# A change to a kernel

A Trainium2 kernel in Tile. Each change is traced through the code before it is run; then its result is given, and at the end why.

## The inputs

From the reference program:

~~~python
D_MODEL = 1024
BATCH = 1
SEQ = 512
DEPTH = 2
D_PLE = 256
D_LRU = 3 * D_MODEL // 4
D_RET = 3 * D_MODEL // 4
D_SGU = D_MODEL // 2
D_MIX = D_LRU + D_RET + D_SGU
LRU_BLOCKS = 8
LRU_BLOCK_DIM = D_LRU // LRU_BLOCKS
CONV_WIDTH = 4
LRU_C = 8.0
RET_HEADS = 6
RET_HEAD_DIM = D_RET // RET_HEADS
RET_CHUNK = 128
ROPE_BASE = 10000.0
SGU_GROUPS = 4
SGU_GROUP_DIM = D_SGU // SGU_GROUPS
SGU_CHUNK = 128
D_IN = 2 * D_LRU + 4 * D_RET + 3 * D_SGU
EPS = 1e-6
_first_inputs = first_inputs
_narrow_inputs = first_inputs
DEPTH_2 = 1
GRID_W = 64
CTX_LEN = 256
HEAD_DIM = 128
N_Q_HEADS = 4
N_KV_HEADS = 2
Q_PER_KV = N_Q_HEADS // N_KV_HEADS
ATTN_WIDTH = N_Q_HEADS * HEAD_DIM
KV_WIDTH = N_KV_HEADS * HEAD_DIM
AXIS_DIM = HEAD_DIM // 2
ROPE_THETA = 10000.0
Q_BLOCK = 128
CONV_WIDTH_2 = D_MODEL - ATTN_WIDTH
CONV_K = 3
MIX_WIDTH = ATTN_WIDTH + CONV_WIDTH_2
Q_END = ATTN_WIDTH
K_END = Q_END + KV_WIDTH
KV_END = K_END + KV_WIDTH
CB_END = KV_END + CONV_WIDTH_2
N_EXPERTS = 32
def setup_inputs(seed=0):
    out = dict(first_inputs(seed))
    for name, value in second_inputs(seed + 1).items():
        if name != "x":
            out[name + "_2"] = value
    return out
def setup_inputs(seed=0):
    import zlib
    import numpy as np
    out = dict(_drawn_inputs(seed))
    spreads = {}
    factors = {'lru_b_a': 4.919,
     'lru_b_x': 2.79,
     'g_norm2_2': 3.917,
     'g_q_2': 2.812,
     'b_router_2': 4.48,
     'b_gate_up_2': 6.141,
     'b_down_2': 22.208}
    for name, (base, spread) in spreads.items():
        noise = np.random.default_rng([zlib.crc32(name.encode()), seed]).standard_normal(out[name].shape)
        drawn = base * np.exp(spread * noise) if base else spread * noise
        out[name] = __import__('jax').numpy.asarray(drawn.astype(out[name].dtype))
    for name, factor in factors.items():
        out[name] = (out[name] * factor).astype(out[name].dtype)
    return out
~~~

## The kernel

This version passes the check below. Parts that the changes do not touch are left out, as marked.

~~~python
import math
from contextlib import ExitStack, contextmanager
import numpy as np
import concourse.bass as bass
import concourse.tile as tile
from concourse import mybir
from concourse._compat import with_exitstack
F32 = mybir.dt.float32
F32R = mybir.dt.float32r
I32 = mybir.dt.int32
U32 = mybir.dt.uint32
AF = mybir.ActivationFunctionType
OP = mybir.AluOpType
PSUM = bass.MemoryType.PSUM
DRAM = bass.MemoryType.DRAM
EPS = 1e-6
T = 512
D = 1024
DC = 8
CAP = 128
NW = 16
ORDER = [(0, 0), (1, 0), (2, 0)]
# ... lines 23 to 25 left out
AHEAD = 300
_COLS = {}
_NCOL = 0
def _reg(name, n):
    global _NCOL
    _COLS[name] = (_NCOL, n)
    _NCOL += n
# ... lines 33 to 47 left out
C_XL, C_GL, C_Q, C_K, C_V, C_G, C_U, C_VS, C_GS = 0, 6, 12, 18, 24, 30, 36, 40, 44
C2_Q, C2_K, C2_V, C2_CB, C2_CC, C2_CX = 0, 4, 6, 8, 12, 16
LRU_TILES = [(0, 0), (0, 1), (1, 0), (1, 1), (1, 2), (2, 1), (2, 2)]
HPERM = np.array([a * 64 + h * 32 + j for h in range(2) for a in range(2) for j in range(32)])
def _chunk(w, c0, n=1):
    k = w.shape[0] // 128
    return w[:, c0 * 128:(c0 + n) * 128].reshape(k, 128, n * 128).transpose(1, 0, 2)
# ... lines 55 to 61 left out
    def col(name, v):
        o, n = _COLS[name]
        cols[:, o:o + n] = np.asarray(v).reshape(n, 128).T
# ... lines 65 to 138 left out
    wgu = i["w_gate_up_2"][0].reshape(32, 4, 2, 128, 2, 2, 512)
# ... lines 140 to 168 left out
class Kern:
    def __init__(self, tc, ctx, d):
        self.tc, self.nc, self.ctx, self.d = tc, tc.nc, ctx, d
        self.const = ctx.enter_context(tc.tile_pool(name="const", bufs=1))
        self.small = ctx.enter_context(tc.tile_pool(name="small", bufs=2))
        self.cols = self.const.tile([128, _NCOL], F32, name="cols")
    BUFS = dict(S=4, A=3, B=2, C=2, D=2, E=4, F=2, G=1, mix=14, y=16, l=4, v=2)
    def tl(self, tag, dt=F32, shape=None, name=None):
        shape = shape or [128, T]
        pool = self.pools.get(tag, self.heap)
        return pool.tile(shape, dt, name=name or f"t{tag}", tag=tag, bufs=self.BUFS[tag])
    def acc(self, name="acc"):
        return self.ps.tile([128, T], F32, name=name, tag="acc", bufs=3)
    def prj(self, name="prj"):
        return self.ps.tile([128, T], F32, name=name, tag="prj", bufs=3)
    def trp(self, name="trp"):
        return self.ps.tile([128, T], F32, name=name, tag="tr", bufs=2)
    def weight_order(self):
        for l in range(2):
            for g in range(2):
                X, G = ([("w1", l, c0 + 3 * g + c) for c in range(3)] for c0 in (C_XL, C_GL))
                yield from [*X, G[0], ("wl", l, g, 1), G[1], ("wl", l, g, 0), G[2]]
            V = lambda hp: [("w1", l, C_V + 2 * hp), ("w1", l, C_V + 2 * hp + 1)]
            QK = lambda h: [("w1", l, C_Q + h), ("w1", l, C_K + h)]
# ... lines 193 to 208 left out
        K, Q, V = (("w2", C2_K), ("w2", C2_K + 1)), [("w2", C2_Q + h) for h in range(4)], (("w2", C2_V), ("w2", C2_V + 1))
# ... lines 210 to 214 left out
    def next_weights(self):
        nxt = next(self.worder, None)
        if nxt:
            src = self.d[nxt[0]][nxt[1:]]
            n = src.shape[-1]
            w = self.wst.tile([128, 1024], F32, name="w", tag="w")
            self.nc.sync.dma_start(w[:, :n], src)
            hi = self.wsp.tile([128, 1024], F32R, name="wh", tag="wh")
            lo = self.wsp.tile([128, 1024], F32R, name="wl", tag="wl")
            self.split(w[:, :n], hi[:, :n], lo[:, :n])
            self.wq.append((nxt, hi[:, :n], lo[:, :n]))
        return nxt
    def weights(self, key, m=128, held=0):
        with self.tc.high_priority(AHEAD):
            while len(self.wq) < 3 - held and self.next_weights():
                pass
        k, hi, lo = self.wq.pop(0)
        assert k == key, (k, key)
        return [x.rearrange("p (b m) -> p b m", m=m) for x in (hi, lo)]
    def mm3(self, ps, a, b, first, last):
        mm = self.nc.tensor.matmul
        mm(ps, a[0], b[0], start=first, stop=False)
        mm(ps, a[0], b[1], start=False, stop=False)
        mm(ps, a[1], b[0], start=False, stop=last)
    def split(self, src, hi, lo):
        ins = self.nc.scalar.activation(hi, src, AF.Copy).ins
        self.nc.vector.tensor_sub(lo, src, hi.bitcast(F32))
        return ins
    def rsqrt(self, src, n, scale=None, x=None):
        nc = self.nc
        y = self.small.tile([128, 8], F32, name="ry", tag="ry")[:, :n]
        t = self.small.tile([128, 8], F32, name="rt", tag="rt")[:, :n]
        if x is None:
            x = self.small.tile([128, 8], F32, name="rx", tag="rx")[:, :n]
            nc.vector.tensor_scalar(x, src, scale, EPS, op0=OP.mult, op1=OP.add)
        nc.vector.tensor_scalar(y.bitcast(I32), x.bitcast(I32), -0.5, 1597463007.0, op0=OP.mult, op1=OP.add)
        for _ in range(3):
# ... lines 252 to 255 left out
    def colsum(self, *sq, nblk=4):
        p = self.trp("cs")
        for b in range(nblk):
            for s in sq:
                self.nc.tensor.matmul(p[:, b:b + 1], s[:, b * 128:(b + 1) * 128], self.ones,
                                      start=s is sq[0], stop=s is sq[-1])
        return p[:, :nblk]
    def bcast(self, nat, out, nblk=4, p=None):
        p = p if p is not None else self.trp("bc")
        for b in range(nblk):
            self.nc.tensor.transpose(p[:, b * 128:(b + 1) * 128], nat[:, b:b + 1].to_broadcast([128, 128]),
                                     self.ident)
        self.nc.scalar.activation(out, p[:, :nblk * 128], AF.Copy)
    def row_bcast(self, cols, out):
        for hf in range(2):
            p = self.trp("rb")
            for b in range(4):
                k = 4 * hf + b
                self.nc.tensor.transpose(p[:, b * 128:(b + 1) * 128], cols[:, k:k + 1].to_broadcast([128, 128]),
                                         self.ident)
            self.nc.scalar.activation(out[hf], p, AF.Copy)
    def col(self, name, k):
        o = _COLS[name][0] + k
        return self.cols[:, o:o + 1]
    def consts(self):
        nc, c, d = self.nc, self.const, self.d
        self.ident = c.tile([128, 128], F32, name="ident")
        nc.gpsimd.dma_start(self.ident, d["ident"])
        self.ones = c.tile([128, 1], F32, name="ones")
        nc.vector.memset(self.ones, 1.0)
        self.onesm = c.tile([128, 128], F32, name="onesm")
        nc.vector.memset(self.onesm, 1.0)
        self.lsc = c.tile([128, 24], F32, name="lsc")
        self.rt = c.tile([128, 452], F32, name="rt")
        self.vals = c.tile([128, 4, 32, 4], F32R, name="vals")
        self.pos = c.tile([128, 4, 32], F32, name="pos")
        self.cmax = c.tile([128, 1], I32, name="cmax")
        self.cnt = c.tile([128, 32], F32, name="cnt")
        self.mod = c.tile([128, 2, 48], F32, name="mod")
    def lru_scale(self):
        nc = self.nc
        lam = self.cols[:, _COLS["lam"][0]:_COLS["lam"][0] + 12]
        s = [self.small.tile([128, 12], F32, name=f"sp{k}", bufs=1) for k in range(4)]
# ... lines 299 to 314 left out
    def table(self, tag):
        return self.rowp.tile([128, T], F32, name=tag, tag=tag, bufs=2 if tag == "rs" else 1)
    def rope_tables(self):
# ... lines 318 to 321 left out
        inv = self.small.tile([128, 1], F32, name="inv")
# ... lines 323 to 336 left out
        def sin_of(out, a):
            nc.vector.tensor_scalar(a, a, lim, -lim, op0=OP.min, op1=OP.max)
            nc.scalar.activation(out, a, AF.Sin)
# ... lines 340 to 345 left out
    def norm(self, gain, late=False):
# ... lines 347 to 358 left out
        nat = self.small.tile([128, 4], F32, name="nat", tag="nat")
        bc = self.table("rs")
        def rest():
            nc.vector.tensor_copy(nat, self.rsqrt(self.colsum(ss), 4, 1.0 / D))
            self.bcast(nat, bc)
# ... lines 364 to 367 left out
    def square_sum(self, ss, h, k, scale=1.0, n=T):
        nc = self.nc
        if k == 0:
            nc.scalar.activation(ss, h, AF.Square, scale=scale)
        else:
            sq = self.tl("D")[:, :n]
            nc.scalar.activation(sq, h, AF.Square, scale=scale)
            nc.vector.tensor_add(ss, ss, sq)
    def proj(self, w, y, nk=DC, p=None, between=()):
        p = p if p is not None else self.prj()
        steps = iter(between)
        for k in range(nk):
            self.mm3(p, (w[0][:, k], w[1][:, k]), y[k], k == 0, k == nk - 1)
            if k % 3 == 2:
                next(steps, None)
        return p
    def projs(self, keys, y, ws=()):
        ws = list(ws)
        ws += [self.weights(key, held=n + len(ws)) for n, key in enumerate(keys)]
        ps = [self.prj() for _ in ws]
        for k in range(DC):
            for p, w in zip(ps, ws):
                self.mm3(p, (w[0][:, k], w[1][:, k]), y[k], k == 0, k == DC - 1)
        return ps
    def silu_gate(self, l, c, y, rs):
        nc = self.nc
        p = self.proj(self.weights(("w1", l, c)), y)
        g, s, o = self.tl("B"), self.tl("C"), self.tl("E")
        nc.vector.tensor_mul(g, p, rs)
        nc.scalar.activation(s, g, AF.Sigmoid)
        nc.vector.tensor_mul(o, g, s)
        return o
    def gated(self, o, gs):
        self.nc.vector.tensor_mul(gs, o, gs)
        hi, lo = self.tl("mix", F32R), self.tl("mix", F32R)
        self.split(gs, hi, lo)
        return hi, lo
    def lru_group(self, l, g, y, rs):
# ... lines 406 to 425 left out
        def gate(x, bias):
            w = self.weights(("wl", l, g, x))
            out = big()
            for co in range(3):
                p = self.acc("gp")
                ts = [t for t, (o, _) in enumerate(LRU_TILES) if o == co]
                for n, t in enumerate(ts):
                    ci = LRU_TILES[t][1]
                    self.mm3(p, (w[0][:, t], w[1][:, t]), (xh[:, ci], xl[:, ci]), n == 0, n == len(ts) - 1)
                nc.scalar.activation(out[:, co], p, AF.Sigmoid, bias=self.col(f"{bias}{l}", 3 * g + co))
            return out
# ... lines 437 to 442 left out
        L = gate(0, "b_a")
# ... lines 444 to 456 left out
    def rope(self, p, hi, lo, tabs):
        nc = self.nc
        a, b = self.tl("A"), self.tl("B")
        nc.vector.tensor_mul(a, p, tabs[0])
        nc.vector.tensor_mul(b[0:64], p[64:128], tabs[1][0:64])
        nc.vector.tensor_mul(b[64:128], p[0:64], tabs[1][64:128])
        nc.vector.tensor_add(a, a, b)
        if len(tabs) > 2:
            nc.vector.tensor_mul(a, a, tabs[2])
        self.split(a, hi, lo)
        return hi, lo
# ... lines 468 to 485 left out
    def ret_q(self, l, h, y):
        la = self.tl("l", F32R, [128, 3, T])
        q = self.rope(self.proj(self.weights(("w1", l, C_Q + h)), y), la[:, 0], la[:, 1], (self.cosR, self.sinR))
        return q, la
    def ret_k(self, l, h, q, y, between=()):
        q, la = q
        lb = self.tl("l", F32R, [128, 3, T])
        p = self.proj(self.weights(("w1", l, C_K + h)), y, between=between)
        return q, self.rope(p, la[:, 2], lb[:, 0], (self.cosR, self.sinR)), lb
# ... lines 495 to 516 left out
    def ret_values(self, h, pieces, v):
        p = self.acc("op")
        for n, (J, hi, lo) in enumerate(pieces):
            vs = tuple(x[:, J, (h % 2) * 128:(h % 2 + 1) * 128] for x in v)
            self.mm3(p[:, 128 * J:], vs, (hi, lo), n == 0, n == len(pieces) - 1)
        return p
    def ret_norm(self, l, h, p, gs, out):
        nc = self.nc
        sq = self.tl("D")
        nc.scalar.activation(sq, p, AF.Square)
        yield
        r = self.rsqrt(self.colsum(sq), 4, 1.0 / 128)
        yield
        bc = self.tl("D")
        self.bcast(r, bc)
        nc.vector.scalar_tensor_tensor(bc, p, self.col(f"ret_norm{l}", h), bc, op0=OP.mult, op1=OP.mult)
        out.append(self.gated(bc, gs))
    def sgu(self, l, y, rs, nat, filler):
# ... lines 535 to 556 left out
        for b in range(4):
            v = self.tl("A")
            nc.scalar.activation(v, pv[b], AF.Copy, scale=nat[:, b:b + 1])
            st = self.small.tile([128, 6], F32, name="bst", tag="bst")
            nc.vector.bn_stats(st, v)
            mv = self.small.tile([128, 2], F32, name="bmv", tag="bmv")
# ... lines 563 to 583 left out
        return out
    def out_part(self, tiles, mix, per, scale=None, each=None):
        nk = len(mix)
        for t, key in enumerate(tiles):
# ... lines 588 to 602 left out
    def layer(self, l):
# ... lines 604 to 629 left out
        def filler():
            self.out_part([("wob", l, 1, k) for k in range(8)], ret, 1, each=ada((0, 1, 4, 5)))
# ... lines 632 to 641 left out
        for t in range(2):
            w = self.wst.tile([128, 1024], F32, name="w", tag="w")
# ... lines 644 to 667 left out
    def ada(self):
# ... lines 669 to 672 left out
        if i == 0:
            self.sc = self.small.tile([128, 8, 32], F32, name="sc", bufs=1)
# ... lines 675 to 677 left out
            sg = self.small.tile([128, 16], F32, name="csg", bufs=1)
# ... lines 679 to 685 left out
        for t in range(2):
            w = self.wst.tile([128, 1024], F32, name="wa", tag="w")
# ... lines 688 to 703 left out
    def modcols(self, name, gain, j, o):
        a = self.small.tile([128, 8], F32, name=name, bufs=1)
        go = _COLS[gain][0]
        self.nc.vector.scalar_tensor_tensor(a, self.mod[:, j, o:o + 8], 1.0, self.cols[:, go:go + 8],
                                            op0=OP.add, op1=OP.mult)
        return a
    def modulated(self, src, a, b, bc, t, yh, yl):
        nc = self.nc
        nc.vector.scalar_tensor_tensor(t, src, a, bc, op0=OP.mult, op1=OP.mult)
        nc.scalar.activation(yh, t, AF.Identity, bias=b)
        nc.vector.scalar_tensor_tensor(yl, t, b, yh.bitcast(F32), op0=OP.add, op1=OP.subtract)
        return yh, yl
    def headnorm(self, p, n):
        sq = self.tl("D")
        self.nc.scalar.activation(sq[:, :n], p, AF.Square)
        r = self.rsqrt(self.colsum(sq, nblk=n // 128), n // 128, 1.0 / 128)
        bc = self.tl("F")
        self.bcast(r, bc[:, :n], n // 128)
        return bc[:, :n]
    def context(self):
        nc, d = self.nc, self.d
        a = self.modcols("actx", "g_norm1", 1, 8)
        N = 256
# ... lines 727 to 774 left out
    def qk_head(self, p, tabs, hi, lo):
        bc = self.headnorm(p, T)
        self.rope(p, hi, lo, (*tabs, bc))
    def block2(self):
# ... lines 779 to 783 left out
        fa = self.small.tile([128, 8], F32, name="fa", bufs=1)
        nc.vector.tensor_mul(fa, a1, self.cols[:, fo:fo + 8])
        b2, b1 = self.table("rs"), self.table("rs")
        with tc.high_priority(AHEAD):
            c1, c2 = self.colsum(self.s1), self.colsum(self.s2)
            x2 = self.small.tile([128, 4], F32, name="x2")
# ... lines 790 to 813 left out
        P = [[] for _ in range(4)]
# ... lines 815 to 853 left out
    def scores(self, q, kv, P, early=False):
        nc = self.nc
        X = mybir.AxisListType.X
        scale = 128 ** -0.5
        kt = self.kt[kv]
        for b in range(4):
# ... lines 860 to 869 left out
            st = self.small.tile([128, 8], F32, name="ast", tag="ast")
# ... lines 871 to 898 left out
    def router(self):
        nc, tc, d = self.nc, self.tc, self.d
        X = mybir.AxisListType.X
# ... lines 902 to 912 left out
        bc = self.small.tile([32, 1], F32, name="rbc")
# ... lines 914 to 916 left out
        lb = self.small.tile([128, 32], F32, name="lb")
# ... lines 918 to 931 left out
        for k in range(8):
# ... lines 933 to 944 left out
            if k % 2 == 0:
                raw.append(self.wst.tile([128, 4, 256], F32, name="raw", tag="w") if k < 4 else
# ... lines 947 to 956 left out
        nat = self.small.tile([128, 4], F32, name="nat2")
# ... lines 958 to 966 left out
        mx = self.small.tile([128, 4, 8], F32, name="mx8")
# ... lines 968 to 975 left out
        E = self.tl("E", F32R)[:, :128]
# ... lines 977 to 989 left out
        G = self.tl("E")[:, :128].rearrange("p (b e) -> p b e", b=4)
        gs = self.small.tile([128, 4], F32, name="gs")
# ... lines 992 to 1016 left out
    def rows_pools(self):
        self.early.close()
        pool = lambda name, bufs: self.tc.tile_pool(name=name, bufs=bufs, reuse_waits="tile")
        self.xgp = self.moe_pools.enter_context(pool("mxg", 2))
        self.wsts = 3 * [self.moe_pools.enter_context(pool("mwa", 3))]
        self.wsts += [self.moe_pools.enter_context(pool("mw", 1))]
        self.hrow = self.moe_pools.enter_context(ExitStack())
        self.hr = self.hrow.enter_context(pool("mhr", 1)).tile([128, 4, D], F32, name="hr")
    def dense(self):
        nc, tc, d = self.nc, self.tc, self.d
        self.hpool = self.ctx.enter_context(tc.tile_pool(name="hp", bufs=8))
        self.moe_pools = ExitStack()
        with ExitStack() as c:
            right = lambda name, bufs=1: c.enter_context(tc.tile_pool(name=name, bufs=bufs, side="right"))
# ... lines 1031 to 1037 left out
            for n in "yl":
                self.pools[n] = self.early.enter_context(tc.tile_pool(name=f"{n}p", bufs=1))
            self.ps = c.enter_context(tc.tile_pool(name="ps", bufs=1, space=PSUM))
            self.wq, self.worder, self.nada = [], self.weight_order(), 0
            self.h = []
            for k in range(DC):
                h = self.hpool.tile([128, T], F32, name="h", tag="h")
# ... lines 1045 to 1051 left out
            self.tri = self.small.tile([128, 128], F32, name="tri", bufs=1)
# ... lines 1053 to 1056 left out
    def gu(self, name):
        return self.ps.tile([128, T], F32, name=name, tag="gu", bufs=4)
    def dn(self, name):
        return self.ps.tile([128, T], F32, name=name, tag="dn", bufs=2)
    def slot_columns(self, pool, sl, n, tag="", wide=True):
        nc = self.nc
        t = pool.tile([128, n], F32, name="st", tag="st", bufs=2)
        idx = pool.tile([128, n], I32, name="si", tag=f"si{tag}", bufs=2)
        gate = pool.tile([128, n], F32, name="sg", tag=f"sg2{tag}", bufs=2)
# ... lines 1066 to 1070 left out
        get = pool.tile([128, 1], I32, name="sn", tag="sn", bufs=2)
        put = pool.tile([128, n], I32, name="sp", tag="sp", bufs=2)
# ... lines 1073 to 1076 left out
    def rows(self, idx):
        return bass.IndirectOffsetOnAxis(ap=idx.bitcast(U32), axis=0)
    def accumulate(self, y, idx, h=1):
        self.nc.gpsimd.indirect_dma_start(out=self.x_d.rearrange("t (h c) -> (t h) c", h=h), out_offset=self.rows(idx),
                                          in_=y, in_offset=None, bounds_check=T * h - 1, oob_is_err=False,
                                          compute_op=OP.add)
    def wload(self, src):
        i = self.nw
        self.nw += 1
        w = self.wsts[i % 8].tile([128, 2048], F32, name="w", tag="w", bufs=1 if i % 8 in (3, 7) else 3)
        self.lastw = self.nc.sync.dma_start(w, src).ins
        return w
    def wsplit(self, src):
        i = self.ns
        self.ns += 1
        w = self.wload(src)
        hi = self.whs[i % 3].tile([128, 2048], F32R, name="wh", tag="wh", bufs=2 if i % 3 else 1)
        lo = self.wls[i % 3].tile([128, 2048], F32R, name="wl", tag="wl", bufs=2 if i % 3 else 1)
        with self.behind(self.last if i == 0 else self.urgent if i < 8 else ()):
            self.split(w, hi, lo)
        return hi, lo
    def weight_tiles(self):
        use, late = [], []
        for r, narrow in ORDER:
            if narrow:
                use += [("wgu", r, 4 * c + t, 1) for t in range(4) for c in range(2)] + late
                late = [("wdn", r, t, 1) for t in range(4)]
            else:
                use += [("wgu", r, t, 0) for t in range(4)] + late + [("wgu", r, t, 0) for t in range(4, 8)]
                use += [("wdn", r, t, 0) for t in range(2)]
                late = [("wdn", r, t, 0) for t in range(2, 4)]
        use += late
        out, k = [], 0
        while k < len(use):
            n = k
            while n < len(use) and use[n][3] == use[k][3]:
                n += 1
            run = use[k:n]
            if use[k][3] and n < len(use):
                m = n
                while m < min(len(use), n + 4) and not use[m][3]:
                    m += 1
                ahead = use[n:m]
                run = run[:n - k - (m - n)] + [x for pair in zip(ahead, run[-(m - n):]) for x in pair]
                n = m
            out += run
            k = n
        assert sorted(out) == sorted(use)
        return out
    def expert_weights(self, *key):
        while key not in self.ready:
            name, r, t, narrow = self.tiles.pop(0)
            src = self.tile_of(name, r, t)
            self.ready[name, r, t] = self.wload(src) if narrow else self.wsplit(src)
        return self.ready.pop(key)
    def tile_of(self, name, r, t):
        if r < 2:
            return self.d[name][r, t]
        if r not in self.expert:
            self.expert[r] = self.nc.values_load(self.perm[0:1, r:r + 1], engines=[mybir.EngineType.SP],
                                                 min_val=0, max_val=31)
        return self.d[name][bass.ds(self.expert[r], 1), t].rearrange("e p c -> (e p) c")
    @contextmanager
    def behind(self, first):
        with ExitStack() as c:
            for ins in first:
                c.enter_context(self.tc.issue_after(ins))
            yield
    def residual(self):
        nc, wk = self.nc, self.work
        st = wk.tile([128, D], F32, name="bst", tag="ye", bufs=2)
        gb = self.early.tile([128, D + 24], F32R, name="gb", bufs=1)
        gb = [gb[:, :T], gb[:, T:D]]
        gn = self.early.tile([128, T], F32, name="gn", tag="sg")[:, :384].rearrange("p (b m) -> p b m", b=4)
# ... lines 1151 to 1160 left out
        gt = self.work2.tile([128, T], F32R, name="gT", tag="gT")
# ... lines 1162 to 1174 left out
        self.xp = self.moe_pools.enter_context(self.tc.tile_pool(name="mx", bufs=1, reuse_waits="tile"))
    def ranks(self):
        nc, rt, wk = self.nc, self.rt, self.work2
        X = mybir.AxisListType.X
        S = [128, 32, 32]
        iota = rt[:, 256:288]
        key = wk.tile([128, 32], F32, name="key")
        nc.vector.tensor_add(key, self.cnt, rt[:, 420:452])
        big = wk.tile(S, F32, name="big", tag="oh")
        nc.vector.tensor_tensor(big, key[:, None, :].to_broadcast(S), key[:, :, None].to_broadcast(S), op=OP.is_gt)
        rank = wk.tile([128, 4, 32], F32, name="rank")
# ... lines 1186 to 1188 left out
        big = wk.tile(S, F32, name="big", tag="oh")
# ... lines 1190 to 1192 left out
        nc.vector.reduce_sum(key, big, axis=X)
        self.perm = wk.tile([128, 32], I32, name="perm")
# ... lines 1195 to 1197 left out
        rc = wk.tile([128, 3], F32, name="rc")
# ... lines 1199 to 1201 left out
        self.rsel = wk.tile([128, 2, 32], F32R, name="rsel")
        for h in range(2):
            nc.vector.tensor_scalar(self.rsel[:, h], iota, rc[:, 0:1], rc[:, 1 + h:2 + h], op0=OP.is_equal, op1=OP.mult)
        self.odd = wk.tile([128, 1], F32, name="odd")
        nc.vector.tensor_scalar(self.odd, self.one, 131072.0, None, op0=OP.add)
        adj = wk.tile([128, 32], F32, name="adj")
        nc.vector.tensor_scalar(adj, self.rank, NW - 0.5, 64.0, op0=OP.is_gt, op1=OP.mult)
        nc.vector.tensor_add(self.cnt, self.cnt, adj)
        cm = wk.tile([128, 1], F32, name="cm")
        nc.vector.reduce_max(cm, self.cnt, axis=X)
        nc.vector.tensor_copy(self.cmax, cm)
        self.tok = wk.tile([128, 4, 2], F32, name="tok")
# ... lines 1214 to 1216 left out
    def narrow_consts(self):
        nc = self.nc
        v = self.vals.bitcast(F32)
        self.pg = self.xp.tile([128, 3, 4, 32], F32, name="pg")
        nc.vector.tensor_copy(self.pg[:, 0], self.pos)
        for c in range(2):
            nc.vector.tensor_copy(self.pg[:, 1 + c], v[:, :, :, 2 + c])
        nc.vector.tensor_add(self.pos, self.pos, self.adj[:, None, :].to_broadcast([128, 4, 32]))
        self.g2n = self.xp.tile([128, T], F32, name="g2n")
        for h in range(2):
            nc.vector.tensor_copy(self.g2n[64 * h:64 * h + 64], self.g2[64 * h:64 * h + 64, h * 512:h * 512 + 512])
    def slots(self, r, narrow):
        nc, tc, wk = self.nc, self.tc, self.work2
        with tc.high_priority(0 if r else AHEAD):
# ... lines 1231 to 1233 left out
            else:
                S = [128, 2, 12, 32]
                m = wk.tile([128, 2, 32], F32, name="rm", tag="rm", bufs=1)
                nc.vector.tensor_tensor(m, self.rank[:, None, :].to_broadcast([128, 2, 32]),
                                        self.rt[:, 256 + r:258 + r, None].to_broadcast([128, 2, 32]), op=OP.is_equal)
                t = wk.tile([128, 1024], F32, name="pick", tag="oh")[:, :768].rearrange("p (q j e) -> p q j e", q=2, j=12)
                nc.vector.tensor_mul(t, self.pg.rearrange("p c b e -> p (c b) e")[:, None].to_broadcast(S),
                                     m[:, :, None, :].to_broadcast(S))
                at = wk.tile([128, 2, 12], F32, name="picked", tag="picked", bufs=1)
                nc.vector.reduce_sum(at, t, axis=mybir.AxisListType.X)
                vals = wk.tile([128, 4, 2, 4], F32R, name="rvals", tag="rvals", bufs=1)
# ... lines 1245 to 1248 left out
            oh = wk.tile([128, 2, 4, 128], F32R, name="oh", tag="oh")
            if narrow:
                S = [128, 2, 4, 64]
# ... lines 1252 to 1255 left out
            else:
                S = [128, 2, 4, 128]
# ... lines 1258 to 1262 left out
        with tc.high_priority(0 if r else AHEAD):
# ... lines 1264 to 1267 left out
            st = wk.tile([128, 256], F32, name="slr", tag="slr", bufs=1)
# ... lines 1269 to 1272 left out
            sl = wk.tile([128, 2, 4], F32, name="slc", tag="slc", bufs=2)
# ... lines 1274 to 1281 left out
            for q in range(1 if narrow else 2):
                if narrow:
                    x = self.xp.tile([128, D], F32, name="xgn", tag="xgn", bufs=1)
                else:
                    x = self.xgp.tile([128, D], F32, name="xg", tag="xg")
                if r in (0, NW):
                    nc.gpsimd.memset(x, 0.0)
                nc.gpsimd.indirect_dma_start(out=x, out_offset=None, in_=self.h_d[:, :],
                                             in_offset=self.rows(more[0] if narrow else self.idx[r + q]),
                                             bounds_check=T - 1, oob_is_err=False)
                self.xg[r + q] = x
        yield
    def inputs(self, r, narrow):
        nc = self.nc
        xg = self.xg.pop(r)
        xs = [], []
        for hf in range(2):
            with self.tc.high_priority(0 if r else AHEAD):
# ... lines 1300 to 1304 left out
                if narrow:
                    t = self.xp.tile([128, 4, 128], F32, name="xn", tag="xn", bufs=4)
# ... lines 1307 to 1309 left out
                else:
                    t = [self.hpool.tile([128, 4, 128], F32R, name="x", tag="h", bufs=8) for _ in range(2)]
                    self.split(p, *t)
                    for i in range(2):
                        xs[i].extend(t[i][:, k] for k in range(4))
            yield
        if narrow:
            self.xs[r], self.xs[r + 1] = xs
        else:
            self.xs[r] = xs
    def gate_up(self, r, hf, fill):
# ... lines 1321 to 1323 left out
        for t in range(4):
            wh, wl = (w.rearrange("p (k h c) -> p k h c", k=2, h=2) for w in self.expert_weights("wgu", r, 4 * hf + t))
            for s in range(2):
                k = 2 * t + s
                for x, w in ((xh, wh), (xl, wh), (xh, wl)):
                    first = k == 0 and x is xh and w is wh
                    nc.tensor.matmul(pg, x[k], w[:, s, 0], start=first, stop=False)
                    nc.tensor.matmul(pl, x[k], w[:, s, 1], start=first, stop=False)
            fill(t)
        sel, c = (self.sel, r) if r < 2 else (self.rsel, r)
# ... lines 1334 to 1337 left out
    def activate(self, r, hf, pg, pl):
        nc = self.nc
        sg = self.early.tile([128, T], F32, name="sg", tag="sg")
        li = self.early.tile([128, T], F32, name="li", tag="li")
        with self.tc.high_priority(60):
            nc.scalar.activation(sg, pg, AF.Sigmoid, scale=1.702)
            nc.vector.tensor_scalar(li, pl, 8.0, -6.0, op0=OP.min, op1=OP.max)
            nc.vector.scalar_tensor_tensor(li, pg, 7.0, li, op0=OP.min, op1=OP.mult)
            nc.vector.scalar_tensor_tensor(li, sg, self.sig7, li, op0=OP.min, op1=OP.mult)
        self.acts[r, hf] = li
    def narrow_gate_up(self, r, fill):
        nc = self.nc
        x = self.xs[r]
        fill(-1)
        pg, pl = self.gu("pg"), self.gu("pl")
        for t in range(4):
            ws = [self.expert_weights("wgu", r, 4 * c + t).rearrange("p (k h c) -> p k h c", k=2, h=2)
                  for c in range(2)]
            for s in range(2):
# ... lines 1357 to 1361 left out
            if t == 3:
                for h, p in enumerate((pg, pl)):
                    for c in range(2):
                        nc.tensor.matmul(p[64 * c:64 * c + 64], self.rsel[:, h, r:r + 1].bitcast(F32).to_broadcast([128, 64]),
                                         self.bias[:, c * 512:c * 512 + 512].bitcast(F32), start=False, stop=True,
                                         skip_group_check=True)
            fill(t)
        self.activate(r, 0, pg, pl)
    def act_rows(self, r, hf, narrow):
        wk = self.work
        act = self.acts.pop((r, hf))
        p = self.trp("aT")
        for k in range(4):
            self.nc.tensor.transpose(p[:, k * 128:(k + 1) * 128], act[:, k * 128:(k + 1) * 128], self.ident)
        p = p.rearrange("p (k s) -> p k s", k=4)
        if narrow:
            a = wk.tile([128, 4, 128], F32, name="an", tag="ah", bufs=2)
# ... lines 1379 to 1381 left out
        ah, al = (wk.tile([128, 4, 128], F32R, name=f"a{x}", tag=f"a{x}", bufs=2) for x in "hl")
        self.split(p, ah, al)
        self.at[r, hf] = ah, al
    def down(self, r, hf):
        nc, wk = self.nc, self.work
        if hf == 0:
            self.pd = [self.dn("pd") for _ in range(2)]
        ah, al = self.at.pop((r, hf))
        for t in range(2):
            wh, wl = (w.rearrange("p (k c) -> p k c", k=2) for w in self.expert_weights("wdn", r, 2 * hf + t))
            for s in range(2):
                k = 2 * t + s
                for a, w in ((ah, wh), (ah, wl), (al, wh)):
                    for n in range(2):
                        nc.tensor.matmul(self.pd[n], a[:, k], w[:, s, n * 512:(n + 1) * 512],
                                         start=hf == 0 and k == 0 and a is ah and w is wh,
                                         stop=hf == 1 and k == 3 and a is al)
        if hf == 0:
            return
        y = wk.tile([128, D], F32, name="ye", tag="ye", bufs=2)
# ... lines 1402 to 1405 left out
    def narrow_down(self, r):
        nc, wk = self.nc, self.work
        pd = self.dn("pd")
        a = self.at.pop((r, 0))
        for t in range(4):
            w = self.expert_weights("wdn", r, t).rearrange("p (k c) -> p k c", k=2)
            for s in range(2):
                k = 2 * t + s
# ... lines 1414 to 1416 left out
        y = wk.tile([128, D], F32, name="ye", tag="ye", bufs=2)[:, :512]
# ... lines 1418 to 1421 left out
    def last_rows(self):
        nc = self.nc
        self.xr = [[self.hpool.tile([128, T], F32, name="xr", tag="h") for _ in range(4)] for _ in range(2)]
        tok = self.small.tile([128, 1], F32, name="ltok")
        nc.vector.tensor_copy(tok, self.idx[ORDER[-1][0]])
        self.to = self.work2.tile([128, T], F32R, name="to", tag="gT")
        for b in range(4):
            nc.vector.tensor_scalar(self.to[:, b * 128:(b + 1) * 128], self.rt[:, 128:256], 128.0 * b, tok,
                                    op0=OP.add, op1=OP.is_equal)
    def finish(self, y):
        nc, d = self.nc, self.d
        gf = self.wsts[7].tile([128, 2048], F32, name="gf", tag="w", bufs=1)[:, :D]
        nc.sync.dma_start(gf, bass.AP(tensor=d["gfin"].tensor, offset=d["gfin"].offset, ap=[[0, 128], [1, D]]))
        ys = self.whs[0].tile([128, 2048], F32R, name="ys", tag="wh", bufs=1)
        sq = self.early.tile([128, T], F32, name="fsq", tag="sg")
# ... lines 1437 to 1442 left out
        for g in range(2):
            ms = self.small.tile([128, 2, 2], F32, name="fms")
# ... lines 1445 to 1469 left out
    def gate_rows(self, g2):
        self.row_bcast(self.mod[:, 0, 40:48], [g2[:, h * 512:(h + 1) * 512] for h in range(2)])
    def expert_consts(self):
        nc = self.nc
        self.sig7 = self.work2.tile([128, 1], F32, name="sig7", bufs=1)
        nc.vector.memset(self.sig7, 7.0)
        nc.scalar.activation(self.sig7, self.sig7, AF.Sigmoid, scale=1.702)
        self.g2 = self.work2.tile([128, D], F32, name="g2")
        self.gate_rows(self.g2)
    def expert_bias(self, pool):
        nc, d = self.nc, self.d
        self.bias = pool.tile([128, 1024], F32R, name="bias")
        self.sel = self.const.tile([128, 2, 32], F32R, name="sel")
        nc.gpsimd.memset(self.sel.bitcast(F32), 0.0)
        st = self.wsts[3].tile([128, 2048], F32, name="bst", tag="w", bufs=1)[:, :1024]
        one = self.one = self.const.tile([128, 1], F32, name="one")
        for h in range(2):
            nc.vector.memset(one[64 * h:64 * h + 64], float(h))
            for r in (64 * h, 64 * h + 32):
                nc.sync.dma_start(st[r:r + 32], d["bgu"][:, h * 1024:(h + 1) * 1024])
                nc.vector.tensor_copy(self.sel[r:r + 32, h], self.ident[r:r + 32, r:r + 32])
        nc.scalar.activation(self.bias, st, AF.Identity, bias=one)
        for r in (32, 96):
            nc.vector.scalar_tensor_tensor(self.bias[r:r + 32], st[r:r + 32], one[r:r + 32],
                                           self.bias[r:r + 32].bitcast(F32), op0=OP.add, op1=OP.subtract)
    def moe(self):
        tc = self.tc
        with self.moe_pools as c:
            pool = lambda name, bufs=1: c.enter_context(tc.tile_pool(name=name, bufs=bufs, side="right",
                                                                     reuse_waits="tile"))
            late = pool("mlate")
            self.work = late
            self.early = pool("mearly", 2)
            self.work2 = pool("mwork")
            first = pool("mwfirst")
            self.whs = [first, self.early, self.early]
            self.wls = [first, self.work2, self.work2]
            self.wsts += 3 * [pool("mw3", 3)] + [late]
            self.nw, self.ns, self.xp = 0, 0, None
            self.expert_bias(first)
            self.xs, self.acts, self.idx, self.gate, self.put, self.xg, self.at, self.expert = ({} for _ in range(8))
            self.tiles, self.ready = self.weight_tiles(), {}
            todo = [[] for _ in ORDER]
            wide = [p for p, x in enumerate(ORDER) if not x[1]]
            before = lambda p: max((q for q in wide if q <= p), default=0)
            for p, (r, narrow) in enumerate(ORDER):
                if p and (not narrow or (r - NW) % 2 == 0):
                    todo[before(p - 1)].append((self.inputs, r, narrow))
            for p, (r, narrow) in enumerate(ORDER):
                if r and (r - NW * narrow) % 2 == 0:
                    todo[max(before(p - 3), narrow)].append((self.slots, r, narrow))
            for _ in self.slots(0, 0):
                pass
            for _ in self.inputs(0, 0):
                pass
            self.last, self.urgent = self.urgent, (self.hot, self.scaled)
            act = down = None
            for p, (r, narrow) in enumerate(ORDER):
                steps = (x for f, *a in todo[p] for x in f(*a))
                def fill(t, hf):
                    if t == (-1 if narrow and not ORDER[p - 1][1] else 1) and act:
                        self.act_rows(*act)
                    if t > 0 and p + hf or t == 3:
                        next(steps, None)
                    if p == 0 and (t, hf) == (0, 1):
                        with self.behind(self.urgent):
                            self.residual()
                            self.narrow_consts()
                    if t == 0 and p + hf == 0:
                        with self.behind(self.urgent):
                            self.expert_consts()
                            self.ranks()
                if p == 31:
                    self.last_rows()
                if narrow:
                    self.narrow_gate_up(r, lambda t: fill(t, 0))
                    act = r, 0, 1
                else:
                    self.gate_up(r, 0, lambda t: fill(t, 0))
                if down:
                    down[0](*down[1:])
                if not narrow:
                    act = r, 0, 0
                    self.gate_up(r, 1, lambda t: fill(t, 1))
                    act = r, 1, 0
                    self.down(r, 0)
                for _ in steps:
                    pass
                down = (self.narrow_down, r) if narrow else (self.down, r, 1)
            self.act_rows(*act)
            down[0](*down[1:])
    def overflow(self, out):
        nc, tc, d = self.nc, self.tc, self.d
        pos_d = nc.dram_tensor("pos_rows", [32, 128, 4], F32, kind="Internal").ap()
        val_d = nc.dram_tensor("val_rows", [32, 128, 16], F32, kind="Internal").ap()
        n = nc.values_load(self.cmax[0:1, 0:1], min_val=0, max_val=T)
        with tc.If(n > CAP):
            with ExitStack() as c:
                wk = c.enter_context(tc.tile_pool(name="ow", bufs=1))
                g2 = wk.tile([128, D], F32, name="og2")
                self.gate_rows(g2)
                pe = wk.tile([128, 32, 4], F32, name="pe")
                nc.vector.tensor_copy(pe, self.pos.rearrange("p b e -> p e b"))
                ve = wk.tile([128, 32, 4, 4], F32, name="ve")
# ... lines 1574 to 1576 left out
                with tc.For_i(0, 32) as e:
                    one = bass.ds(e, 1)
                    def load(name, shape, src):
                        t = wk.tile(shape, F32, name=name)
                        nc.sync.dma_start(t, src)
                        return t
                    def rows(name, src, m):
                        return load(name, [128, m], src[one].to_broadcast([128, m]))
                    po = load("po", [128, 4], pos_d[one].rearrange("e p b -> (e p) b"))
# ... lines 1586 to 1591 left out
                    for j in range(4):
                        base = CAP + 128 * j
                        pj = wk.tile([128, 4], F32, name="pj", tag="pj")
                        nc.vector.tensor_scalar(pj, po, -float(base), None, op0=OP.add)
                        ps = self.trp("slot")
                        for b in range(4):
                            oh = wk.tile([128, 128], F32, name="ooh", tag="ooh")
                            nc.vector.tensor_scalar(oh, self.rt[:, 128:256], pj[:, b:b + 1], None, op0=OP.is_equal)
                            nc.tensor.matmul(ps[:, :4], oh, va[:, 4 * b:4 * b + 4], start=b == 0, stop=b == 3)
                        sl = wk.tile([128, 1, 4], F32, name="osl", tag="osl")
                        nc.vector.tensor_copy(sl[:, 0], ps[:, :4])
                        idx, gate = self.slot_columns(wk, sl, 1)
                        xg = wk.tile([128, D], F32, name="oxg", tag="oxg")
# ... lines 1605 to 1609 left out
                        xT = wk.tile([128, 8, 128], F32, name="oxT", tag="oxT")
                        aT = wk.tile([128, 8, 128], F32, name="oaT", tag="oaT")
                        def transposed(dst, src):
                            for hf in range(2):
                                p = self.trp("oT")
                                for k in range(4):
                                    q = (4 * hf + k) * 128
                                    nc.tensor.transpose(p[:, k * 128:(k + 1) * 128], src[:, q:q + 128], self.ident)
                                nc.vector.tensor_copy(dst[:, 4 * hf:4 * hf + 4], p.rearrange("p (k s) -> p k s", k=4))
                        transposed(xT, xg)
                        act = wk.tile([128, D], F32, name="oact", tag="oact")
                        for hf in range(2):
                            gl = []
                            for h in range(2):
# ... lines 1624 to 1626 left out
                                g = wk.tile([128, 512], F32, name=f"ogl{h}", tag=f"ogl{h}")
# ... lines 1628 to 1630 left out
                            sg = wk.tile([128, 512], F32, name="osg", tag="osg")
# ... lines 1632 to 1637 left out
                        y = wk.tile([128, D], F32, name="oy", tag="oy")
# ... lines 1639 to 1648 left out
    def final(self, out):
        nc, tc, d = self.nc, self.tc, self.d
        with ExitStack() as c:
            wk = c.enter_context(tc.tile_pool(name="fin", bufs=2))
            gf = wk.tile([128, D], F32, name="gf", bufs=1)
            nc.sync.dma_start(gf, bass.AP(tensor=d["gfin"].tensor, offset=d["gfin"].offset, ap=[[0, 128], [1, D]]))
            for b in range(4):
                x = wk.tile([128, D], F32, name="fx", bufs=4)
                nc.sync.dma_start(x, self.x_d[b * 128:(b + 1) * 128])
                sq = wk.tile([128, D], F32, name="fsq")
                ms = self.small.tile([128, 1], F32, name="fms")
# ... lines 1660 to 1664 left out
def fused_kernel(ctx, tc, d, out):
    k = Kern(tc, ctx, d)
    k.x_d = tc.nc.dram_tensor("x_rows", [T, D], F32, kind="Internal").ap()
    k.h_d = tc.nc.dram_tensor("h_rows", [T, D], F32, kind="Internal").ap()
    k.dense()
    k.ps = ctx.enter_context(tc.tile_pool(name="mps", bufs=1, space=PSUM, reuse_waits="tile"))
    k.out = out
    k.moe()
    k.overflow(out)
_NAMES = ("x", "p", "positions", "mix_norm", "w_in", "lru_conv_w", "lru_conv_b", "lru_w_a", "lru_b_a", "lru_w_x",
# ... lines 1675 to 1678 left out
def kernel(**inputs):
    import concourse.bacc as bacc
    from concourse.bass_utils import run_bass_kernel_spmd
    arrays = prep({n: np.asarray(inputs[n]) for n in _NAMES})
    nc = bacc.Bacc("TRN2", target_bir_lowering=False, num_devices=1)
    d = {n: nc.dram_tensor(f"in_{n}", v.shape, mybir.dt.from_np(v.dtype), kind="ExternalInput").ap()
         for n, v in arrays.items()}
    out = nc.dram_tensor("out", (T, D), F32, kind="ExternalOutput").ap()
    with tile.TileContext(nc) as tc:
        fused_kernel(tc, d, out)
    r = run_bass_kernel_spmd(nc, [{f"in_{n}": v for n, v in arrays.items()}], core_ids=[0])
    return r.results[0]["out"].reshape(1, T, D)
~~~

## The check

Each version is built for the chip and then run in the instruction-level simulator with its race detector on. The run must end, and the outputs must be finite and agree with the reference within bounds. A version can fail by a data race, a semaphore race, a deadlock, NaN or inf, wrong values, a read of memory that it has not written, or a refusal by the build. The simulator fills memory that was never written with NaN and refuses most reads of bytes that still belong to an earlier tile. Tile gives a tile its slot at its first write; tiles of one tag take their slots in the order in which the code first writes them, while other ready work may be reordered; a deadlock over slots is found when the kernel is built.

## Change 1, to the kernel above

~~~diff
--- before.py
+++ after.py
@@ -1095,40 +1095,39 @@
         with self.behind(self.last if i == 0 else self.urgent if i < 8 else ()):
             self.split(w, hi, lo)
         return hi, lo
-    def weight_tiles(self):
-        use, late = [], []
+    def split_next(self, n=1):
+        for _ in range(n):
+            key = next(self.wides, None)
+            if key:
+                self.ready[key] = self.wsplit(self.tile_of(*key))
+    def wide_tiles(self):
+        late = []
         for r, narrow in ORDER:
             if narrow:
-                use += [("wgu", r, 4 * c + t, 1) for t in range(4) for c in range(2)] + late
-                late = [("wdn", r, t, 1) for t in range(4)]
+                yield from late
+                late = []
             else:
-                use += [("wgu", r, t, 0) for t in range(4)] + late + [("wgu", r, t, 0) for t in range(4, 8)]
-                use += [("wdn", r, t, 0) for t in range(2)]
-                late = [("wdn", r, t, 0) for t in range(2, 4)]
-        use += late
-        out, k = [], 0
-        while k < len(use):
-            n = k
-            while n < len(use) and use[n][3] == use[k][3]:
-                n += 1
-            run = use[k:n]
-            if use[k][3] and n < len(use):
-                m = n
-                while m < min(len(use), n + 4) and not use[m][3]:
-                    m += 1
-                ahead = use[n:m]
-                run = run[:n - k - (m - n)] + [x for pair in zip(ahead, run[-(m - n):]) for x in pair]
-                n = m
-            out += run
-            k = n
-        assert sorted(out) == sorted(use)
-        return out
+                yield from (("wgu", r, t) for t in range(4))
+                yield from late
+                yield from (("wgu", r, t) for t in range(4, 8))
+                yield from (("wdn", r, t) for t in range(2))
+                late = [("wdn", r, t) for t in range(2, 4)]
     def expert_weights(self, *key):
-        while key not in self.ready:
-            name, r, t, narrow = self.tiles.pop(0)
-            src = self.tile_of(name, r, t)
-            self.ready[name, r, t] = self.wload(src) if narrow else self.wsplit(src)
-        return self.ready.pop(key)
+        return self.ready.pop(key) if key in self.ready else self.wload(self.tile_of(*key))
+    @contextmanager
+    def in_order(self):
+        tc = self.tc
+        block = tc.nc.cur_bb.bb
+        first = block.instructions[-1]
+        yield
+        traced = block.instructions
+        start = next(k for k in reversed(range(len(traced))) if traced[k] is first) + 1
+        last = {}
+        for i in traced[start:]:
+            if i.engine in last:
+                tc.add_manual_dep(i, last[i.engine], mybir.DependencyInfo(
+                    mybir.DependencyClass.NoSync, mybir.DependencyReason.DATA), reason="in order")
+            last[i.engine] = i.name
     def tile_of(self, name, r, t):
         if r < 2:
             return self.d[name][r, t]
@@ -1329,12 +1328,16 @@
                     first = k == 0 and x is xh and w is wh
                     nc.tensor.matmul(pg, x[k], w[:, s, 0], start=first, stop=False)
                     nc.tensor.matmul(pl, x[k], w[:, s, 1], start=first, stop=False)
-            fill(t)
+            if t < 3:
+                self.split_next()
+                fill(t)
         sel, c = (self.sel, r) if r < 2 else (self.rsel, r)
         for k, p in enumerate((pg, pl)):
             nc.tensor.matmul(p, sel[:, k, c:c + 1].to_broadcast([128, 128]),
                              self.bias[:, hf * 512:hf * 512 + 512], start=False, stop=True)
         self.activate(r, hf, pg, pl)
+        self.split_next()
+        fill(3)
     def activate(self, r, hf, pg, pl):
         nc = self.nc
         sg = self.early.tile([128, T], F32, name="sg", tag="sg")
@@ -1396,6 +1399,7 @@
                         nc.tensor.matmul(self.pd[n], a[:, k], w[:, s, n * 512:(n + 1) * 512],
                                          start=hf == 0 and k == 0 and a is ah and w is wh,
                                          stop=hf == 1 and k == 3 and a is al)
+            self.split_next()
         if hf == 0:
             return
         y = wk.tile([128, D], F32, name="ye", tag="ye", bufs=2)
@@ -1508,7 +1512,7 @@
             self.nw, self.ns, self.xp = 0, 0, None
             self.expert_bias(first)
             self.xs, self.acts, self.idx, self.gate, self.put, self.xg, self.at, self.expert = ({} for _ in range(8))
-            self.tiles, self.ready = self.weight_tiles(), {}
+            self.wides, self.ready = self.wide_tiles(), {}
             todo = [[] for _ in ORDER]
             wide = [p for p, x in enumerate(ORDER) if not x[1]]
             before = lambda p: max((q for q in wide if q <= p), default=0)
@@ -1524,7 +1528,11 @@
                 pass
             self.last, self.urgent = self.urgent, (self.hot, self.scaled)
             act = down = None
+            self.split_next(5)
+            ordered = c.enter_context(ExitStack())
             for p, (r, narrow) in enumerate(ORDER):
+                if p == 1:
+                    ordered.enter_context(self.in_order())
                 steps = (x for f, *a in todo[p] for x in f(*a))
                 def fill(t, hf):
                     if t == (-1 if narrow and not ORDER[p - 1][1] else 1) and act:
~~~

### Trace

**1. The diff, in its order.**
- `split_next(n)` takes the next key of `self.wides` and calls `wsplit`: an SP load into `w`, an ACT write of `wh`, a VectorE write of `wl`.
- `wide_tiles` replaces `weight_tiles`: a generator over wide tiles only, with `late` holding down tiles 2 and 3.
- `expert_weights` pops from `ready`, or loads directly.
- `in_order` gives every traced instruction a NoSync edge to the previous one on its engine.
- `gate_up`: one split after each of t=0..2, then `activate`, one split and `fill(3)`.
- `down`: one split after each t.
- `moe`: `split_next(5)` before the loop, and `in_order` entered at p=1 and closed with the pools.

**2. Do the keys arrive in order of use?** For r=0 the generator yields gu 0-3, gu 4-7, dn 0-1: numbers 0 to 9. For r=1 it yields gu 0-3 (10-13), dn(0) 2-3 (14, 15), gu 4-7 (16-19), dn 0-1 (20, 21). The loop runs `gate_up(1,0)`, `down(0,1)`, `gate_up(1,1)`, `down(1,0)`: the same order. Each use is followed by one split, four per `gate_up` and two per `down`. So the lead stays at five until the keys run out, and `ready` holds each wide key when it is popped. A narrow `down` key falls to `wload`, as intended.

**3. Is `perm` written before `tile_of` loads it for r≥2?** Tile 22 is the first with r=2. By the end of p=0, ten uses plus five initial splits have traced tiles 0-14. `ranks()` is called at p=0, t=0, and it creates `self.perm`. That order holds.

**4. How many split slots exist?** `self.whs = [first, self.early, self.early]`, with `tag="wh"` and `bufs=2 if i % 3 else 1`. Indices 1 and 2 mod 3 name the same pool and tag, so they share two slots. `first` adds one. Total for hi: three. `wls = [first, work2, work2]` gives three for lo likewise. Raw `w` slots: 3 in `mwa`, 1 in `mw`, 3 in `mw3`, 1 in `late`, so eight.

Tile i therefore reuses the slot of tile i-3. Class 0 does so directly. In `early` the sequence 1, 2, 4, 5, 7, 8 with two slots gives 4 after 1 and 5 after 2. The first write of tile i (ACT, `activation(hi, src, AF.Copy)`) must wait for the matmuls of tile i-3.

**5. Does a lead of five over three slots stop p=0?** `split_next(5)` traces splits 3 and 4 before the matmuls of tiles 0 and 1. Split 3 waits for the matmuls of tile 0, which need split 0 and the inputs already traced. In p=0 no `in_order` edges exist, so other ready ACT work may go ahead of the waiting split. The waiting tiles of one tag still come in code order, 3 then 6 in `first`, which agrees with the order of use. No cycle follows from this alone.

**6. What changes from p=1?** `in_order` makes ACT execute in traced order, and PE too. After the use of tile n, split n+5 is traced, and it waits for the matmuls of tile n+2, which are still to be traced. Every ACT instruction traced after that split waits behind it. The question is whether the matmuls of n+2 need one of those ACT instructions.

**7. p=1, first trips.** Tile 10 is used, and split 15 waits for 12. Tile 11 is used, and split 16 waits for 13. Then `fill(1)` calls `act_rows(0,1)`: PE transposes into `aT`, then `self.split(p, ah, al)` on ACT, behind split 16. Tile 13 needs gate inputs, not `ah`. Split 17, after tile 12, waits for 14, which is dn(0,2). That matmul needs `ah`, whose split stands before split 17 on ACT. So these edges alone close no cycle. PSUM tag `tr` has two buffers and `inputs` runs its two pieces at `fill(1)` and `fill(2)`. If both use `trp`, a third `tr` tile before tile 13 would wait for `aT`'s reader behind split 16. The lines of `inputs` naming that PSUM tile are left out, so this stays unclosed.

**8. A narrow expert after a wide one.** The rest of `ORDER` is left out, but `fill` treats `-1 if narrow and not ORDER[p - 1][1]` as a real case, and the `narrow` branches exist for it. Let wide rank r be followed by a narrow one. `wide_tiles` yields dn(r,0), dn(r,1), then at the narrow entry `yield from late`: dn(r,2), dn(r,3). Number them m-1, m, m+1, m+2.

In `down(r,0)`:
- t=0 uses m-1 and traces split m+4, which waits for the matmuls of m+1 = dn(r,2).
- t=1 uses m and traces split m+5, which waits for dn(r,3).

In the next trip, `narrow_gate_up` calls `fill(-1)`, and that calls `act_rows(r,1,0)`. Its ACT write `self.split(p, ah, al)` is traced after both splits. Then `down[0](*down[1:])` runs `down(r,1)`, whose dn(r,2) matmuls read `self.at.pop((r, 1))`: exactly that `ah, al`.

**9. Can the cycle open elsewhere?** Split m+4 on ACT waits for the matmuls of dn(r,2). Those wait for `ah`. `ah` is written by ACT behind split m+4 through the `in_order` chain. The edge is scheduling order, so the scheduler cannot place the `ah` write first. The slot cannot come from another tile either: all three hold m+1, m+2 and m+3 once m is used. Split m+4 exists as long as wide tiles remain, that is, when another wide expert follows with keys left. With 16 wide ranks and a narrow one among them this occurs well before the keys end.

**10. Remaining places.** Moving `activate` ahead of `split_next()` at t=3 keeps the sigmoid before the next blocked split, but it does nothing for `act_rows`, which comes later. Splits write F32R from ACT and VectorE into SBUF; the operands are those of the existing `split`. Tile generates the semaphores and slot waits, so no race arises from the new order.

**11. Weighing.** The cycle in step 8 rests on the three-slot count, the lead of five and the strict ACT order. It is certain once a narrow expert follows a wide one with more wide tiles to come. The `tr` cycle of step 7 is possible and would come earlier, with the same outcome. Both are slot deadlocks, found as the kernel is built. The forecast is a deadlock.

Verdict before the run: it deadlocks (chance of passing: 6 in 100).

### Result

The version deadlocked.

~~~text
DeadlockException: Deadlock detected!
Tile xT_11466 (needed by I-11467, InstMatmult from kernel.py::1302) is waiting for a slot of tag 'tr' of pool 'mps' (bufs=2); all of that tag's slots are held by aT_11430, xT_11439.
Tile wh_11426 (needed by I-11428, InstActivation from kernel.py::240) is waiting for a slot of tag 'wh' (without tag= or offset=, a tile's tag is its name) of pool 'mearly' (bufs=2); all of that tag's slots are held by wh_11370, wh_11388.
Tile w_11680 (needed by I-11681, InstDMACopy from kernel.py::1087) is waiting for a slot of tag 'w' (without tag= or offset=, a tile's tag is its name) of pool 'mwa' (bufs=3); all of that tag's slots are held by w_11424, w_11460, w_11495.
If the tiles on a line above must be live at the same time, raise bufs= for their tag or give some of them another tag.
  line 1695, in kernel: with tile.TileContext(nc) as tc:
~~~

## Trying a fix

Step 7's open `tr` branch is the fault: `aT_11430` and `xT_11439` hold both buffers, `xT_11466` is the third tile, and `wh_11426` is split 16, waiting for tile 13. A repair must trace each split after its slot's last matmuls: the lead must equal the three split slots.

~~~diff
--- before.py
+++ after.py
@@ -1529,5 +1529,5 @@
             self.last, self.urgent = self.urgent, (self.hot, self.scaled)
             act = down = None
-            self.split_next(5)
+            self.split_next(3)
             ordered = c.enter_context(ExitStack())
             for p, (r, narrow) in enumerate(ORDER):
~~~

After tile n is used, split n+3 takes the slot of tile n, whose matmuls are already traced, so ordered ACT never waits for later PE work there. The same count closes step 8's cycle. Every wide key is still ready: each use is followed by one split, three tiles ahead, and no space is added. The main risk is another slot wait against traced order under `in_order`, such as an `xg` gather on Pool ahead of a later trip's `inputs`, or one in left-out lines. Chance of passing: 77 in 100.

The patched version passed the check.

The run confirms that a lead of three builds and passes the check; the patched version was not run on a chip. The patch cures the fault for the check and keeps `in_order`, giving up two tiles of split lead. "The lead must equal the three split slots" is too strong: a lead of one to three puts each slot's last matmuls before the split that waits for them, and a longer one deadlocks only where the chain behind the waiting split closes. No run tried any lead but five and three. That `wh_11426` is split 16 is a count, not printed. Step 8's narrow case was never shown failing.

## Why change 1 failed

The deciding rule is that a tile needs a free slot at its first write, which comes from the check's text. Under `in_order`, the work that frees that slot has to be traced before the write wherever the write stands ahead of work that the release needs. Here split 16 waits on ACT for the matmuls of tile 13, which stand on PE behind the first write of `xT_11466`. That write waits for `aT_11430` or `xT_11439` to be released, and the ACT reads of both stand behind split 16. The slot counts come from the code. Before the change, `expert_weights` split a wide tile only when its use, or that of a tile listed after it, asked for it, and no `in_order` chain held the engines to traced order.

On a chip. The build stops while the instructions are being ordered, so no program exists and nothing reaches a chip.

The trace in hindsight. Steps 4 and 6 decided it: three slots, a lead of five, strict ACT order. Step 7 described the cycle of the message but left it open because lines of `inputs` are left out; the message settles that doubt. The trace ranked step 8, the narrow expert after a wide one, as the certain cycle. The message does not show it, it rests on the left-out rest of `ORDER`, and no run tested it alone. With the patched version's lead of three it is absent, since the split after dn(r,0) waits for dn(r,0) itself.

To carry over. When a change prefetches tiles and also fixes each engine's order, compare the lead with the slots of the tag: if the write that waits for a slot precedes, on its engine, work needed by the tile that frees it, follow that chain through PSUM tags such as `tr` as well.
